# A change to a kernel

A Trainium2 kernel in Tile for eight cores. Each change is traced through the code before it is run; then its result is given, and at the end why.

## The inputs

From the reference program:

~~~python
D_MODEL = 1024
BATCH = 1
SEQ = 512
DEPTH = 2
GRID_W = 64
HEAD_DIM = 64
EPS = 1e-6
NA_HEADS = 6
NA_WIN_H = 8
NA_WIN_W = 16
A_WIDTH = NA_HEADS * HEAD_DIM
MLA_HEADS = 6
MLA_Q_RANK = 256
MLA_KV_RANK = 128
MLA_NOPE = 64
MLA_ROPE = 32
MLA_QK = MLA_NOPE + MLA_ROPE
MLA_V = 64
B_WIDTH = MLA_HEADS * MLA_V
ROPE_THETA = 10000.0
Q_BLOCK = 128
CONV_GROUPS = 4
CONV_CH = CONV_GROUPS * HEAD_DIM
CONV_W = 3
C_WIDTH = CONV_CH
D_MIX = A_WIDTH + B_WIDTH + C_WIDTH
IN_SIZES = (A_WIDTH, A_WIDTH, A_WIDTH, MLA_Q_RANK, MLA_KV_RANK, MLA_ROPE, C_WIDTH, C_WIDTH, C_WIDTH)
IN_COLS = sum(IN_SIZES)
N_EXPERTS = 16
EXPERT_FF = 1024
CAPACITY_FACTOR = 2
kernel_name = 'hybrid_natten_mla_shortconv_ec_moe'
_drawn_inputs = setup_float32
def setup_float32(seed: int = 0) -> dict:
    key = jax.random.key(0)
    ks = jax.random.split(key, 22)
    f32 = jnp.float32
    def nrm(k, shape, scale):
        return jax.random.normal(k, shape, f32) * scale
    def gain(k, shape):
        return 1.0 + 0.05 * jax.random.normal(k, shape, f32)
    res_scale = (2 * DEPTH) ** -0.5
    return {
        'x': nrm(ks[0], (BATCH, SEQ, D_MODEL), 1.0),
        'norm_mix': gain(ks[1], (DEPTH, D_MODEL)),
        'w_in': nrm(ks[2], (DEPTH, D_MODEL, IN_COLS), D_MODEL ** -0.5),
        'q_norm_a': gain(ks[3], (DEPTH, HEAD_DIM)),
        'k_norm_a': gain(ks[4], (DEPTH, HEAD_DIM)),
        'rpb': nrm(ks[5], (DEPTH, NA_HEADS, 2 * NA_WIN_H - 1, 2 * NA_WIN_W - 1), 0.1),
        'cq_norm': gain(ks[6], (DEPTH, MLA_Q_RANK)),
        'w_uq': nrm(ks[7], (DEPTH, MLA_Q_RANK, MLA_HEADS * MLA_QK), MLA_Q_RANK ** -0.5),
        'ckv_norm': gain(ks[8], (DEPTH, MLA_KV_RANK)),
        'w_ukv': nrm(ks[9], (DEPTH, MLA_KV_RANK, MLA_HEADS * (MLA_NOPE + MLA_V)), MLA_KV_RANK ** -0.5),
        'q_norm_b': gain(ks[10], (DEPTH, MLA_QK)),
        'k_norm_b': gain(ks[11], (DEPTH, MLA_QK)),
        'conv_w': nrm(ks[12], (DEPTH, CONV_W, CONV_CH), CONV_W ** -0.5),
        'out_norm': gain(ks[13], (DEPTH, D_MIX)),
        'w_out': nrm(ks[14], (DEPTH, D_MIX, D_MODEL), D_MIX ** -0.5 * res_scale),
        'norm_ffn': gain(ks[15], (DEPTH, D_MODEL)),
        'w_router': nrm(ks[16], (DEPTH, D_MODEL, N_EXPERTS), D_MODEL ** -0.5),
        'b_router': nrm(ks[17], (DEPTH, N_EXPERTS), 0.01),
        'w_gate': nrm(ks[18], (DEPTH, N_EXPERTS, D_MODEL, EXPERT_FF), D_MODEL ** -0.5),
        'w_up': nrm(ks[19], (DEPTH, N_EXPERTS, D_MODEL, EXPERT_FF), D_MODEL ** -0.5),
        'w_down': nrm(ks[20], (DEPTH, N_EXPERTS, EXPERT_FF, D_MODEL), EXPERT_FF ** -0.5),
    }
def setup_float32(seed=0):
    import zlib
    import numpy as np
    out = dict(_drawn_inputs(seed))
    spreads = {}
    factors = {'b_router': 22.387}
    for name, (base, spread) in spreads.items():
        noise = np.random.default_rng([zlib.crc32(name.encode()), seed]).standard_normal(out[name].shape)
        drawn = base * np.exp(spread * noise) if base else spread * noise
        out[name] = jnp.asarray(drawn.astype(out[name].dtype))
    for name, factor in factors.items():
        out[name] = (out[name] * factor).astype(out[name].dtype)
    return out
def setup_inputs():
    return {k: jnp.asarray(v).astype(jnp.bfloat16) for k, v in setup_float32(0).items()}
~~~

## The kernel

This version passes the check below. Parts that the changes do not touch are left out, as marked.

~~~python
import ml_dtypes
import numpy as np
import concourse.bass as bass
from concourse import mybir
F32 = mybir.dt.float32
BF = mybir.dt.bfloat16
ALU = mybir.AluOpType
AF = mybir.ActivationFunctionType
AX = mybir.AxisListType
ALL = ("core_a", "core_b", "hbm")
GROUPS = [list(range(8))]
NEG = -30000.0
EPS = 1e-6
NRING = 12
def input_shard_spec():
    s = (None, ALL, None, None)
    return {"w_gate": s, "w_up": s, "w_down": s, "conv_w": (None, None, ALL)}
def _consts():
    bfd = ml_dtypes.bfloat16
    p = np.arange(128)
    hi, lo = p // 64, p % 64
    ident = np.eye(128, dtype=np.float32)
# ... lines 23 to 32 left out
    J = (lo[:, None] == lo[None, :]).astype(np.float32)
    M0 = J * (hi[:, None] == 0)
    M1 = J * (hi[:, None] == 1)
    BO = (hi[:, None] == hi[None, :]).astype(np.float32)
    I2 = (lo[:, None] == np.arange(64)[None, :]).astype(np.float32)
    R = np.arange(8)
# ... lines 39 to 48 left out
    T = np.arange(4)[None, :] * 128 + p[:, None]
# ... lines 50 to 59 left out
def bc(ap, n):
    return ap.unsqueeze(len(ap.shape)).to_broadcast(list(ap.shape) + [n])
def kernel(tc, ins, outs):
    nc = tc.nc
    V, A, G, SP = nc.vector, nc.scalar, nc.gpsimd, nc.sync
# ... lines 65 to 72 left out
    hd = pid % 6
    cvD = [nc.dram_tensor(f"cvD{l}", [8, 32, 64], BF) for l in range(2)]
    def dap(name, off, dims):
        return bass.AP(ins[name], off, dims)
    def sync_dep(a, b):
        tc.add_manual_dep(a.ins, b.ins.name, mybir.DependencyInfo(mybir.DependencyClass.Sync, mybir.DependencyReason.DATA), reason="pace")
    with tc.sbuf_pool(name="sb", bufs=1) as sb, tc.sbuf_pool(name="wk", bufs=2) as wk, tc.sbuf_pool(name="f2p", bufs=4) as f2p, tc.sbuf_pool(name="rg", bufs=NRING) as rg, tc.psum_pool(name="pp", bufs=7) as pp, tc.psum_pool(name="pw", bufs=1) as pw:
        def ps(dt=F32):
            return pp.tile([128, 512 if dt == F32 else 1024], dt, name="ps", tag="ps")
        def f2(name):
            return f2p.tile([128, 512], F32, name=name, tag="f2")
        stream = []
        depth = [2]
        def wdma(out, in_):
            d = SP.dma_start(out=out, in_=in_)
            stream.append(d)
            if len(stream) > depth[0]:
                sync_dep(d, stream[-1 - depth[0]])
            return d
        ring = {}
# ... lines 93 to 98 left out
        def load_unit(u):
            w = rg.tile([128, 8, 512], BF, name="ring", tag="ring")
# ... lines 101 to 127 left out
            return ds
        def prefetch(n, gate=None):
            for _ in range(n):
                if nxt[0] < len(units):
                    ds = load_unit(units[nxt[0]])
                    if gate is not None:
                        for d in ds[:4]:
                            sync_dep(d, gate)
                        gate = None
                    nxt[0] += 1
        A.preload_act_table_set("natural_log_exp_and_others")
        xb = sb.tile([128, 512], BF, name="xb")
        xv = ins["x"][0].rearrange("(r n c) (h f) -> n h c r f", r=8, n=8, c=8, h=2)
        cf = sb.tile([128, cf_np.shape[1]], F32, name="cf")
        grow = sb.tile([128, 2, 2, 512], BF, name="grow")
        cbf = sb.tile([128, cbf_np.shape[1]], BF, name="cbf")
        A.dma_start(out=xb[0:64, :], in_=xv[bass.ds(pid, 1), 0].squeeze(0))
        A.dma_start(out=xb[64:128, :], in_=xv[bass.ds(pid, 1), 1].squeeze(0))
# ... lines 146 to 149 left out
        prm = sb.tile([32, 128], BF, name="prm")
        V.memset(prm[:], 0.0)
        prefetch(1)
        w16 = sb.tile([8, 2, 6, 248], BF, name="w16", tag="bigB")
        for l in range(2):
            SP.dma_start(out=w16[:, l], in_=dap("rpb", l * 2790, [[31, 8], [465, 6], [1, 248]]))
        oneh = sb.tile([8, 56], BF, name="oneh")
        SP.dma_start(out=oneh[:], in_=oneh_d[:, :])
        prefetch(1, gd)
        prc = sb.tile([6, 128], BF, name="prc")
        pq = sb.tile([128, 6], F32, name="pq")
        G.dma_start(out=prc[0:4, :], in_=ins["cq_norm"][:, :].rearrange("l (h p) -> (l h) p", p=128))
        G.dma_start(out=prc[4:6, :], in_=ins["ckv_norm"][:, :])
        wuq_b = sb.tile([128, 2, 2, 96], BF, name="wuq_b")
        for l in range(2):
            G.dma_start(out=wuq_b[:, l], in_=ins["w_uq"][l].rearrange("(k p) c -> p k c", p=128)[:, :, bass.ds(hd * 96, 96)])
        wukv = sb.tile([128, 2, 128], BF, name="wukv")
# ... lines 167 to 170 left out
        ropg = sb.tile([128, 2, 2, 32], BF, name="ropg")
        mask = sb.tile([128, 4, 256], BF, name="mask", tag="mask")
        prg = sb.tile([12, 128], BF, name="prg")
        def mid_params(gate):
            d = A.dma_start(out=prm[14:20, 0:32], in_=ins["conv_w"][:, :, :].rearrange("l t c -> (l t) c"))
            sync_dep(d, gate)
            A.dma_start(out=prm[20:24, :], in_=dap("out_norm", 768, [[1024, 2], [128, 2], [1, 128]]))
            d = SP.dma_start(out=rot[:, 0:256].rearrange("p (b c) -> p b c", b=4), in_=rot_d[:, :, :])
            sync_dep(d, gate)
            for i, nm in enumerate(("q_norm_b", "k_norm_b")):
                SP.dma_start(out=ropg[:, i], in_=dap(nm, 64, [[0, 128], [96, 2], [1, 32]]))
            SP.dma_start(out=mask[:], in_=mask_d[:, :, :])
        brow = sb.tile([128, 2, 16], BF, name="brow")
        wr = sb.tile([128, 2, 8, 16], BF, name="wr")
        idxrow = f2("idxrow")
        def late_params(gate):
            d = SP.dma_start(out=cf[:, 136:], in_=cf_d[:, 136:])
            sync_dep(d, gate)
            for l in range(2):
                for z in range(2):
                    SP.dma_start(out=prg[6 * l:6 * l + 6, z * 64:z * 64 + 64], in_=dap("out_norm", l * 1024 + z * 384, [[64, 6], [1, 64]]))
            SP.dma_start(out=brow[:], in_=dap("b_router", 0, [[0, 128], [16, 2], [1, 16]]))
            for l in range(2):
                SP.dma_start(out=wr[:, l], in_=ins["w_router"][l].rearrange("(k p) e -> p k e", p=128))
            for h in range(2):
                SP.dma_start(out=grow[h * 64:(h + 1) * 64, 1], in_=dap("norm_ffn", h * 512, [[0, 64], [1024, 2], [1, 512]]))
            SP.dma_start(out=idxrow[:], in_=idxrow_d[:, :])
        J = cf[:, 0:128]
        neps, sqn, e1, e64, e96, e256, e384, ec1 = (cf[:, 128 + i:129 + i] for i in range(8))
        identf = cf[:, 136:264]
        BO = cf[:, 264:392]
        M = [cf[:, 392:520], cf[:, 520:648]]
# ... lines 203 to 209 left out
        x = sb.tile([128, 512], F32, name="x")
        def allgather(out_ap, in_ap, pat, key="repeat"):
            with tc.collective(replica_groups=GROUPS, shared_outs=[out_ap], sems=1) as cc:
                inc = cc.remote_dma_broadcast_einops(out_ap, in_ap, remote_sem=cc.sems[0], **{key: pat})
                cc.wait_inc(cc.sems[0], inc if isinstance(inc, int) else 16, acquire=[out_ap])
        def rsq(out, in_, bias, scale=1.0):
            A.activation(out, in_, AF.Ln, bias=bias, scale=scale)
            return A.activation(out, out, AF.Exp, scale=-0.5)
        wps = pw.tile([128, 512], F32, name="warm")
# ... lines 219 to 221 left out
        class PE:
            @staticmethod
            def matmul(*a, **k):
                lastpe[0] = nc.tensor.matmul(*a, **k)
                return lastpe[0]
            @staticmethod
            def transpose(*a, **k):
                lastpe[0] = nc.tensor.transpose(*a, **k)
                return lastpe[0]
        T = PE
        def warm(n, after=None):
            with tc.issue_after(lastpe[0].ins):
                for i in range(n):
                    w = nc.tensor.matmul(wps[:], lhsT=ident, rhs=grow[:, 0].rearrange("p l f -> p (l f)")[:, 0:512], start=True, stop=True)
                    if after is not None and i == 0:
                        sync_dep(w, after)
            lastpe[0] = w
        def norm(gi, l, x):
            junk = wk.tile([128, 512], BF, name="junk", tag="junk")
            ss = wk.tile([128, 2], F32, name="ss", tag="ss")
            p = ps()
            np_ = 2 if (gi == 0 and l) else 1
            for h in range(np_):
                o = slice(h * 512 // np_, (h + 1) * 512 // np_)
                A.activation(junk[:, o], x[:, o], AF.Square, scale=1.0 / 32.0, accum_out=ss[:, h:h + 1])
                T.matmul(p[:, 0:1], lhsT=J, rhs=ss[:, h:h + 1], start=(h == 0), stop=(h == np_ - 1))
            if gi or l:
                warm(5)
            r = wk.tile([128, 1], F32, name="r", tag="r")
            rsq(r[:], p[:, 0:1], e1)
            hn = sb.tile([128, 512], BF, name="hn", tag="hn")
            V.scalar_tensor_tensor(out=hn[:], in0=x[:], scalar=r[:], in1=grow[:, gi, l, :], op0=ALU.mult, op1=ALU.mult)
            pt = ps(BF)
            for c in range(4):
                T.transpose(pt[:, c * 128:(c + 1) * 128], hn[:, c * 128:(c + 1) * 128], ident)
            hT = sb.tile([128, 4, 128], BF, name="hT", tag="hT")
            hTop[0] = V.tensor_copy(hT[:].rearrange("p c t -> p (c t)"), pt[:, 0:512])
            warm(2)
            return hn, hT
        def softmax(S, n, lsum, j):
            nm = wk.tile([128, 1], F32, name="nm", tag="nm")
            V.tensor_reduce(out=nm[:], in_=S[:, 0:n], axis=AX.X, op=ALU.max, negate=True)
            P = wk.tile([128, 512], BF, name="P", tag="P", bufs=3)
            lastexp[0] = A.activation(P[:, 0:n], S[:, 0:n], AF.Exp, bias=nm[:], accum_out=lsum[:, j:j + 1])
            return P
        X = sb.tile([128, 256], BF, name="Xc")
        V.memset(X[64:128, 0:128], 0.0)
        kTa = sb.tile([64, 640], BF, name="kTa")
        V.memset(kTa[:, 0:64], 0.0)
        V.memset(kTa[:, 576:640], 0.0)
        vx = sb.tile([128, 4, 64], BF, name="vx")
        V.memset(vx[0:64, 3], 0.0)
        V.memset(vx[64:128, 0], 0.0)
        up = sb.tile([32, 528], BF, name="up")
        V.memset(up[:, 0:1], 0.0)
        V.memset(up[:, 527:528], 0.0)
        pc = sb.tile([128, 32], F32, name="pc")
        pg = sb.tile([128, 12], F32, name="pg")
        gka = sb.tile([64, 2], F32, name="gka")
        gkb = sb.tile([96, 2], F32, name="gkb")
        gcv = sb.tile([128, 4], F32, name="gcv")
        dgw = sb.tile([32, 6, 32], BF, name="dgw")
        bob = sb.tile([128, 128], BF, name="bob")
        oneb = sb.tile([128, 128], BF, name="oneb")
        nind = sb.tile([128, 2], BF, name="nind")
        rope = sb.tile([128, 2, 2, 4, 64], F32, name="rope")
        wuq = sb.tile([128, 2, 2, 128], BF, name="wuq")
        w16t = sb.tile([8, 2, 47, 8], BF, name="w16t")
        V.memset(w16t[:], 0.0)
        biasM = sb.tile([128, 2, 4, 256], BF, name="biasM")
        tau = sb.tile([128, 8, 512], BF, name="tau")
        def derive_a():
            pt = ps(BF)
            T.transpose(pt[:, 0:6], prc[:], ident[0:6, 0:6])
            V.tensor_copy(pq[:], pt[:, 0:6])
            for l in range(2):
                for k in range(2):
                    A.activation(wuq[:, l, k, 0:96], wuq_b[:, l, k, :], AF.Copy, scale=pq[:, 2 * l + k:2 * l + k + 1])
                A.activation(wukv[:, l], wukv[:, l], AF.Copy, scale=pq[:, 4 + l:5 + l])
            wq4 = wuq[:].rearrange("p l k c -> p (l k) c")
            V.tensor_copy(wq4[:, :, 96:112], wq4[:, :, 80:96])
            V.tensor_copy(wq4[:, :, 112:128], wq4[:, :, 64:80])
        def derive_b():
            pt = ps(BF)
            T.transpose(pt[:, 0:32], prm[:], ident[0:32, 0:32])
            V.tensor_copy(pc[:], pt[:, 0:32])
            V.tensor_tensor(out=gka[:], in0=pc[0:64, 6:8], in1=pc[0:64, 8:10], op=ALU.mult)
            V.tensor_scalar(out=gka[:], in0=gka[:], scalar1=8.0, scalar2=None, op0=ALU.mult)
            V.memset(gkb[:], 96.0 ** 0.5)
            V.tensor_tensor(out=gkb[0:64, :], in0=pc[0:64, 10:12], in1=pc[0:64, 12:14], op=ALU.mult)
            V.tensor_scalar(out=gkb[0:64, :], in0=gkb[0:64, :], scalar1=96.0 ** 0.5, scalar2=None, op0=ALU.mult)
            V.tensor_scalar(out=gcv[:], in0=pc[:, 20:24], scalar1=16.0, scalar2=None, op0=ALU.mult)
            for t in range(3):
                G.tensor_tensor(out=dgw[:, t], in0=ident[0:32, 0:32], in1=pc[0:32, 14 + t:15 + t].to_broadcast([32, 32]), op=ALU.mult)
        def derive_rope(E, l):
            rv = rot[:, 0:256].rearrange("p (b c) -> p b c", b=4)
            if True:
                for i in range(2):
                    for o0, o1, i0, i1 in ((0, 32, 0, 32), (32, 48, 16, 32), (48, 64, 0, 16)):
                        E.tensor_tensor(out=rope[:, i, l, :, o0:o1], in0=rv[:, :, o0:o1], in1=ropg[:, i, l, i0:i1].unsqueeze(1).to_broadcast([128, 4, i1 - i0]), op=ALU.mult)
        def derive_c():
            pt = ps(BF)
            T.transpose(pt[:, 0:12], prg[:], ident[0:12, 0:12])
            V.tensor_scalar(out=pg[:], in0=pt[:, 0:12], scalar1=384.0 ** 0.5, scalar2=None, op0=ALU.mult)
            V.tensor_copy(bob[:], BO)
            V.memset(oneb[:], 1.0)
            for e in range(2):
                V.tensor_scalar(out=nind[:, e:e + 1], in0=M[e][:, 0:1], scalar1=0.0, scalar2=None, op0=ALU.mult)
                V.memset(nind[e * 64:e * 64 + 64, e:e + 1], -1.0)
        def derive_d():
            for t in range(3, 6):
                G.tensor_tensor(out=dgw[:, t], in0=ident[0:32, 0:32], in1=pc[0:32, 14 + t:15 + t].to_broadcast([32, 32]), op=ALU.mult)
        def derive_bias(l):
            V.tensor_copy(w16t[:, l, 8:39], w16[:, l, bass.ds(hd, 1), :].squeeze(1).rearrange("p (k o) -> p o k", k=8))
            pb = ps()
            for i in range(4):
                for g in range(4):
                    c = 4 * g + i
                    T.matmul(pb[32 * g:32 * g + 32, 0:256], lhsT=oneh[:, 24 - 8 * i:56 - 8 * i], rhs=w16t[:, l, 15 - c:47 - c, :].rearrange("p o k -> p (o k)"), start=(i == 0), stop=(i == 3), tile_position=(0, 32 * g))
            return pb
        def derive_mask(l, pb):
            V.tensor_tensor(out=biasM[:, l], in0=mask[:], in1=pb[:, 0:256].unsqueeze(1).to_broadcast([128, 4, 256]), op=ALU.add)
        def derive_tau():
            for R in range(8):
                V.tensor_scalar(out=tau[:, R, :], in0=idxrow[:], scalar1=idxcol[:, R:R + 1], scalar2=-1e-36, op0=ALU.is_lt, op1=ALU.mult)
        for l in range(2):
            wl, wn = ring["lat", l], ring["na", l]
            hn, hT = norm(0, l, Xp if l else xb)
            with tc.issue_after(hTop[0].ins):
                V.tensor_copy(x[:], Xp[:] if l else xb[:])
            agT = sb.tile([128, 8, 4, 128], BF, name="agT", tag="bigA")
            allgather(agT[:].rearrange("p r c t -> p r (c t)"), hT[:].rearrange("p c t -> p (c t)"), "R p f -> S p R f")
            def hk(k):
                return hT[:, k % 4, (k // 4) * 64:(k // 4) * 64 + 64]
            def ak(R, k):
                return agT[:, R, k % 4, (k // 4) * 64:(k // 4) * 64 + 64]
            if l == 0:
                mid_params(hTop[0])
            P3 = ps()
            for k in range(8):
                T.matmul(P3[0:64, 0:256], lhsT=hk(k), rhs=wl[:, k, 0:256], start=(k == 0), stop=(k == 7))
                T.matmul(P3[64:128, 128:288], lhsT=hk(k), rhs=wl[:, k, 256:416], start=(k == 0), stop=(k == 7))
            if l:
                warm(5)
            else:
                pb0 = derive_bias(0)
            st = wk.tile([128, 1], F32, name="st", tag="st")
            junk = wk.tile([128, 512], BF, name="junk", tag="junk")
            A.activation(junk[0:64, 0:256], P3[0:64, 0:256], AF.Square, accum_out=st[0:64, :])
            A.activation(junk[64:128, 0:128], P3[64:128, 128:256], AF.Square, accum_out=st[64:128, :])
            V.tensor_copy(X[64:128, 0:32], P3[64:128, 256:288])
            rc_ = wk.tile([128, 1], F32, name="rc_", tag="rc_")
            rco = rsq(rc_[:], st[:], neps)
            V.tensor_scalar(out=X[0:64, :], in0=P3[0:64, 0:256], scalar1=rc_[0:64, :], scalar2=sqn[0:64, :], op0=ALU.mult, op1=ALU.mult)
            V.tensor_scalar(out=X[64:128, 128:256], in0=P3[64:128, 128:256], scalar1=rc_[64:128, :], scalar2=sqn[64:128, :], op0=ALU.mult, op1=ALU.mult)
            pt = ps(BF)
            for c in range(2):
                T.transpose(pt[:, c * 128:(c + 1) * 128], X[:, c * 128:(c + 1) * 128], ident)
            cT = sb.tile([128, 256], BF, name="cT", tag="cT")
            V.tensor_copy(cT[:], pt[:, 0:256])
            if l:
                warm(8)
            else:
                derive_rope(V, 0)
                with tc.issue_after(rco.ins):
                    derive_a()
            agL = sb.tile([128, 8, 2, 128], BF, name="agL", tag="agL")
            allgather(agL[:].rearrange("p r c t -> p r (c t)"), cT[:], "R p f -> S p R f")
            PA, PV = ps(), ps()
            for b in range(4):
                for k in range(8):
                    for g in range(2):
                        m = T.matmul(PA[g * 64:g * 64 + 64, b * 128:b * 128 + 128], lhsT=ak(2 * b + g, k), rhs=wn[:, k, 0:128], start=(k == 0), stop=(k == 7))
                        if b == 2 and k == g == 0:
                            gate = m
            for b in range(4):
                for k in range(8):
                    for g in range(2):
                        T.matmul(PV[g * 64:g * 64 + 64, b * 128:b * 128 + 64], lhsT=ak(2 * b + g, k), rhs=wn[:, k, 128:192], start=(k == 0), stop=(k == 7))
            if l == 0:
                late_params(gate)
            prefetch(6 if l else 5, gate)
            sqa = f2("sqa")
            A.activation(sqa[:], PA[:], AF.Square)
            ssa = wk.tile([128, 8], F32, name="ssa", tag="ssa")
            V.tensor_reduce(out=ssa[:], in_=sqa[:].rearrange("p (j c) -> p j c", j=8), axis=AX.X, op=ALU.add)
            ra_ = wk.tile([128, 8], F32, name="ra_", tag="ra_")
            rsq(ra_[:], ssa[:], e64)
            ah = sb.tile([128, 8, 64], BF, name="ah", tag="ah")
            aho = V.tensor_tensor(out=ah[:], in0=PA[:].rearrange("p (j c) -> p j c", j=8), in1=bc(ra_[:], 64), op=ALU.mult)
            PQ, PK = ps(), ps()
            for b in range(4):
# ... lines 414 to 425 left out
            qTa = sb.tile([64, 512], BF, name="qTa", tag="qTa")
            A.activation(kTa[:, 64:576], pta[0:64, 512:1024], AF.Copy, scale=gka[:, l:l + 1])
            V.tensor_copy(qTa[:], pta[0:64, 0:512])
            if l == 0:
                with tc.issue_after(aho.ins):
                    derive_mask(0, pb0)
            SA = [ps(), ps()]
# ... lines 433 to 436 left out
            PC = ps()
# ... lines 438 to 440 left out
            vN = sb.tile([128, 4, 2, 64], BF, name="vN", tag="vN")
            qk = sb.tile([128, 2, 4, 96], BF, name="qk", tag="qk")
            rp = f2("rp")
            rpv = rp[:].rearrange("p (i b c) -> p i b c", i=2, b=4)
            ssb = wk.tile([128, 8], F32, name="ssb", tag="ssb")
# ... lines 446 to 456 left out
            rb = wk.tile([128, 8], F32, name="rb", tag="rb")
# ... lines 458 to 472 left out
            qTb = sb.tile([96, 512], BF, name="qTb", tag="qTb")
            kTb = sb.tile([96, 512], BF, name="kTb", tag="kTb")
# ... lines 475 to 480 left out
            lsum = wk.tile([128, 8], F32, name="lsum", tag="lsum")
            O = ps()
            SM = [None] * 4
            def smla(b):
                SM[b] = ps()
                T.matmul(SM[b][:, :], lhsT=qTb[:, b * 128:b * 128 + 128], rhs=kTb[:], start=True, stop=True)
            smla(0)
            smla(1)
            nma = wk.tile([128, 4], F32, name="nma", tag="nma")
# ... lines 490 to 498 left out
            for b in range(4):
                P = wk.tile([128, 256], BF, name="Pa", tag="Pa", bufs=4)
# ... lines 501 to 508 left out
            for h in range(2):
                PT = wk.tile([128, 2, 2, 128], BF, name="PTa", tag="PTa")
# ... lines 511 to 515 left out
            for b in range(4):
                PT = PTs[b // 2]
                T.matmul(O[:, b * 128:b * 128 + 64], lhsT=PT[:, b % 2, 0, :], rhs=vN[:, b, 0, :], start=True, stop=False)
                T.matmul(O[:, b * 128:b * 128 + 64], lhsT=PT[:, b % 2, 1, :], rhs=vx[:, b, :], start=False, stop=True)
            def tp(b):
                if b % 2 == 0:
                    ptm[0] = ps(BF)
                z = b % 2 * 512
                for c in range(4):
                    T.transpose(ptm[0][:, z + c * 128:z + (c + 1) * 128], Ps[b][:, c * 128:(c + 1) * 128], ident)
                PT = wk.tile([128, 4, 128], BF, name="PT", tag="PT")
                if b % 2:
                    A.copy(PT[:].rearrange("p c t -> p (c t)"), ptm[0][:, z:z + 512])
                else:
                    V.tensor_copy(PT[:].rearrange("p c t -> p (c t)"), ptm[0][:, z:z + 512])
                return PT
            def om(b, PT):
                for c in range(4):
                    T.matmul(O[:, b * 128 + 64:b * 128 + 128], lhsT=PT[:, c, :], rhs=vN[:, c, 1, :], start=(c == 0), stop=(c == 3))
# ... lines 535 to 538 left out
            PY = ps()
            for t in range(3):
                T.matmul(PY[32:64, :], lhsT=dgw[:, 3 * l + t, :], rhs=up[:, 8 * t:8 * t + 512], start=(t == 0), stop=(t == 2), tile_position=(0, 32))
            om(0, Pm[0])
            Ps.append(softmax(SM[3], 512, lsum, 7))
            om(1, Pm[1])
            yb = sb.tile([32, 512], BF, name="yb", tag="yb")
            ybo = V.tensor_tensor(out=yb[:], in0=PY[32:64, :], in1=ccs[32:64, :], op=ALU.mult)
            allgather(cvD[l][:, :, :], yb[:].rearrange("p (s f) -> p s f", s=8), "R p S f -> S R p f", key="rearrange")
            yv = sb.tile([128, 2, 64], BF, name="yv", tag="yv")
            G.dma_start(out=yv[:], in_=cvD[l][:, :, :].rearrange("(h j) p f -> (j p) h f", h=2))
            for b in (2, 3):
                om(b, tp(b))
            if l == 0:
                with tc.issue_after(ybo.ins):
                    derive_c()
            linv = wk.tile([128, 8], F32, name="linv", tag="linv")
            V.reciprocal(out=linv[:], in_=lsum[:])
            o = sb.tile([128, 4, 128], BF, name="o", tag="o")
            V.tensor_tensor(out=o[:].rearrange("p b (i c) -> p (b i) c", i=2), in0=O[:].rearrange("p (j c) -> p j c", j=8), in1=bc(linv[:], 64), op=ALU.mult)
            pt = ps(BF)
            for b in range(4):
                T.transpose(pt[:, b * 128:b * 128 + 128], o[:, b, :], ident)
            oT = sb.tile([128, 8, 64], BF, name="oT", tag="oT")
            V.tensor_copy(oT[:].rearrange("p s t -> p (s t)"), pt[:, 0:512])
            wo = [ring["out", l, dh] for dh in range(2)]
            Y = ps()
            T.matmul(Y[:, :], lhsT=identf, rhs=x[:], start=True, stop=False, skip_group_check=True)
            def outp(lt, kk, stop):
                for dh in range(2):
                    T.matmul(Y[dh * 64:dh * 64 + 64, :], lhsT=lt, rhs=wo[dh][:, kk, :], start=False, stop=stop, skip_group_check=True)
            ysq = wk.tile([128, 2, 64], BF, name="ysq", tag="ysq")
            A.activation(ysq[:], yv[:], AF.Square)
            pcv = ps()
            for h in range(2):
                T.matmul(pcv[:, 0:64], lhsT=oneb[:], rhs=ysq[:, h, :], start=(h == 0), stop=(h == 1))
            rcv = wk.tile([128, 64], F32, name="rcv", tag="rcv")
            rsq(rcv[:], pcv[:, 0:64], e256)
            yT = sb.tile([128, 2, 64], BF, name="yT", tag="yT")
            for h in range(2):
                V.scalar_tensor_tensor(out=yT[:, h, :], in0=yv[:, h, :], scalar=gcv[:, 2 * l + h:2 * l + h + 1], in1=rcv[:], op0=ALU.mult, op1=ALU.mult)
            rcO = sb.tile([128, 8, 64], BF, name="rcO", tag="rcO")
            allgather(rcO[:], oT[:], "R p S f -> S p R f", key="rearrange")
            sqo = wk.tile([128, 512], BF, name="junk", tag="junk")
            sqov = sqo[:, 0:384].rearrange("p (r t) -> p r t", r=6)
            gate = A.activation(sqov, rcO[:, 0:6, :], AF.Square)
            po = ps()
            for R in range(6):
                T.matmul(po[:, 0:64], lhsT=bob[:], rhs=sqov[:, R, :], start=(R == 0), stop=(R == 5))
            for h in range(2):
                outp(yT[:, h, :], 6 + h, False)
            ro = wk.tile([128, 64], F32, name="ro", tag="ro")
            rsq(ro[:], po[:, 0:64], e384)
            mO = sb.tile([128, 6, 64], BF, name="mO", tag="mO")
            og = f2("og")
            ogv = og[:, 0:384].rearrange("p (r t) -> p r t", r=6)
            V.tensor_tensor(out=ogv, in0=rcO[:, 0:6, :], in1=bc(pg[:, 6 * l:6 * l + 6], 64), op=ALU.mult)
            mop = V.tensor_tensor(out=mO[:], in0=ogv, in1=ro[:].unsqueeze(1).to_broadcast([128, 6, 64]), op=ALU.mult)
            prefetch(4, gate)
            for R in range(6):
                outp(mO[:, R, :], R, R == 5)
            warm(5)
            if l == 0:
                with tc.issue_after(mop.ins):
                    derive_tau()
                    derive_d()
            hn, hT = norm(1, l, Y)
            with tc.issue_after(hTop[0].ins):
                V.tensor_copy(x[:], Y[:])
            L = ps()
            for d in range(2):
                for k in range(8):
                    T.matmul(L[d * 64:d * 64 + 64, 0:16], lhsT=hk(k), rhs=wr[:, l, k, :], start=(k == 0), stop=(k == 7))
            warm(10)
            lg = wk.tile([128, 16], F32, name="lg", tag="lg")
            V.tensor_tensor(out=lg[:], in0=L[:, 0:16], in1=brow[:, l, :], op=ALU.add)
            nm = wk.tile([128, 1], F32, name="nm", tag="nm")
            V.tensor_reduce(out=nm[:], in_=lg[:], axis=AX.X, op=ALU.max, negate=True)
            ex = wk.tile([128, 8, 2], F32, name="ex", tag="ex")
            es = wk.tile([128, 1], F32, name="es", tag="es")
            A.activation(ex[:].rearrange("p s e -> p (s e)"), lg[:], AF.Exp, bias=nm[:], accum_out=es[:])
            rs = wk.tile([128, 1], F32, name="rs", tag="rs")
            V.reciprocal(out=rs[:], in_=es[:])
            affp = sb.tile([128, 8], F32, name="affp", tag="affp")
            for e in range(2):
                V.tensor_scalar(out=affp[e * 64:e * 64 + 64, :], in0=ex[e * 64:e * 64 + 64, :, e], scalar1=rs[e * 64:e * 64 + 64, :], scalar2=None, op0=ALU.mult)
            acol = sb.tile([128, 8], F32, name="acol", tag="acol")
            agH = sb.tile([128, 8, 512], BF, name="agH", tag="bigB")
            with tc.collective(replica_groups=GROUPS, shared_outs=[acol[:], agH[:]], sems=2) as cc:
                i0 = cc.remote_dma_broadcast_einops(acol[:], affp[:], remote_sem=cc.sems[0], rearrange="R p S -> S p R")
                i1 = cc.remote_dma_broadcast_einops(agH[:], hn[:], remote_sem=cc.sems[1], repeat="R p f -> S p R f")
                cc.wait_inc(cc.sems[0], i0, acquire=[acol[:]])
                cc.wait_inc(cc.sems[1], i1, acquire=[agH[:]])
            dgf = f2("dg")
            dg = dgf[:].rearrange("p (r t) -> p r t", r=8)
# ... lines 634 to 637 left out
            rk = sb.tile([128, 2, 8], F32, name="rk", tag="rk")
            G.tensor_copy(rk[:, :, 4:8], acol[:].rearrange("p (h r) -> p h r", h=2))
            D = ps()
            T.matmul(D[:, 0:32], lhsT=onesf, rhs=kc, start=True, stop=False, skip_group_check=True)
            Ds = sb.tile([128, 2, 2, 8], F32, name="Ds", tag="Ds")
            Sm = sb.tile([128, 8, 2, 64], BF, name="Sm", tag="Sm")
            def onehot(r0, r1):
                h = r0 // 4
                V.tensor_tensor(out=Sm[:, r0:r1], in0=iota.unsqueeze(1).unsqueeze(1).to_broadcast([128, r1 - r0, 2, 64]), in1=bc(Ds[:, h, :, r0 % 4:(r1 - 1) % 4 + 1].rearrange("p e r -> p r e"), 64), op=ALU.is_equal)
            def colsums(R, S0, S1):
                for S in range(S0, S1):
                    for d in range(2):
                        T.matmul(D[d * 64:d * 64 + 64, 0:32].rearrange("p (h e r) -> p h e r", h=2, e=2)[:, S // 4, :, S % 4], lhsT=cmp[:, (S - R) * 64:(S - R) * 64 + 64], rhs=nind[:], start=False, stop=False, skip_group_check=True)
            for R in range(8):
                n = 512 - 64 * R
                cmp = wk.tile([128, 512], BF, name="P", tag="P", bufs=3)
                rkop = V.scalar_tensor_tensor(out=cmp[:, 0:n], in0=A2[:, 64 * R:512], scalar=acol[:, R:R + 1], in1=tau[:, R, 64 * R:512], op0=ALU.subtract, op1=ALU.is_gt, accum_out=rk[:, R // 4, R % 4:R % 4 + 1])
                if R == 1:
                    gate = rkop
                if R < 4:
                    colsums(R, R + 1, 4)
                if R % 4 == 3:
                    h = R // 4
                    for e in range(2):
                        T.matmul(D[:, h * 16 + e * 8:h * 16 + e * 8 + 8], lhsT=M[e], rhs=rk[:, h, :], start=False, stop=True, skip_group_check=True)
                    (V.tensor_copy if h else A.copy)(Ds[:, h].rearrange("p e r -> p (e r)"), D[:, h * 16:h * 16 + 16])
                    if h:
                        onehot(4, 8)
                    else:
                        sd = sb.tile([128, 3, 2, 64], BF, name="sd", tag="sd")
                        for i in range(3):
                            for e in range(2):
                                A.activation(sd[:, i, e, :], iota, AF.Abs, scale=-1.0, bias=Ds[:, 0, e, i:i + 1])
                        A.activation(Sm[:, 0:3], sd[:], AF.Relu, scale=-1.0, bias=ec1)
                colsums(R, max(R + 1, 4), 8)
                if R == 5:
                    onehot(3, 4)
                if R in (0, 2):
                    warm(3, rkop)
            warm(3)
            depth[0] = 3
            prefetch(3 if l else 6, gate)
            depth[0] = 2
            abf = sb.tile([128, 8, 2], BF, name="abf", tag="abf")
            G.tensor_copy(abf[:].rearrange("p (h r) e -> p h e r", h=2), Ds[:, :, :, 4:8])
            xsT = sb.tile([128, 8, 128], BF, name="xsT", tag="xsT")
            Gp = [ps(), ps()]
            for c in range(4):
                for R in range(8):
                    for dh in range(2):
                        if True:
                            T.matmul(Gp[dh][:, c * 128:c * 128 + 128], lhsT=agH[dh * 64:dh * 64 + 64, R, c * 128:c * 128 + 128], rhs=Sm[dh * 64:dh * 64 + 64, R].rearrange("p e s -> p (e s)"), start=(R == 0), stop=(R == 7), skip_group_check=True)
            for c in range(2):
                A.copy(xsT[:, 2 * c:2 * c + 2, :].rearrange("p c t -> p (c t)"), Gp[0][:, 256 * c:256 * c + 256])
                V.tensor_copy(xsT[:, 4 + 2 * c:6 + 2 * c, :].rearrange("p c t -> p (c t)"), Gp[1][:, 256 * c:256 * c + 256])
            Hgu = {}
            for nm_ in ("w_gate", "w_up"):
                for q in range(2):
                    H = Hgu[nm_, q] = ps()
                    for i, k in enumerate((0, 1, 4, 5, 2, 3, 6, 7)):
                        for e in range(2):
                            T.matmul(H[e * 64:e * 64 + 64, :], lhsT=xsT[:, k, e * 64:e * 64 + 64], rhs=ring[nm_, l, e, q][:, k, :], start=(i == 0), stop=(i == 7))
            hg = [wk.tile([128, 512], BF, name="hg", tag="PT") for q in range(2)]
            for q in range(2):
                sg, vv = f2("sg"), f2("vv")
                A.activation(sg[:], Hgu["w_gate", q][:], AF.Exp, scale=-1.0)
                A.activation(sg[:], sg[:], AF.Ln, bias=ec1)
                A.activation(sg[:], sg[:], AF.Exp, scale=-1.0)
                V.tensor_tensor(out=vv[:], in0=sg[:], in1=Hgu["w_gate", q][:], op=ALU.mult)
                V.tensor_tensor(out=hg[q][:], in0=vv[:], in1=Hgu["w_up", q][:], op=ALU.mult)
            hTe = [sb.tile([128, 4, 128], BF, name="hTe", tag=t) for t in ("o", "oT")]
            Yp = [ps(), ps()]
            pth = ps(BF)
            def hidT(q):
                for c in range(4):
                    T.transpose(pth[:, q * 512 + c * 128:q * 512 + c * 128 + 128], hg[q][:, c * 128:c * 128 + 128], ident)
                for z, cp in enumerate((A.copy, V.tensor_copy)):
                    cp(hTe[q][:, 2 * z:2 * z + 2, :].rearrange("p c t -> p (c t)"), pth[:, q * 512 + z * 256:q * 512 + z * 256 + 256])
            def down(a, f0, f1):
                for f in range(f0, f1):
                    for e in range(2):
                        T.matmul(Yp[a][e * 64:e * 64 + 64, :], lhsT=hTe[f // 4][:, f % 4, e * 64:e * 64 + 64], rhs=ring["w_down", l, e, a][:, f, :], start=(f == 0), stop=(f == 7))
            hidT(0)
            pt = ps(BF)
            for R in range(8):
                T.transpose(pt[:, R * 64:R * 64 + 64], Sm[0:64, R].rearrange("p e s -> p (e s)"), ident[0:64, 0:64])
            STm = sb.tile([128, 8, 64], BF, name="STm", tag="STm")
            A.copy(STm[:].rearrange("p r t -> p (r t)"), pt[:, 0:512])
            gp = ps()
            for R in range(8):
                T.matmul(gp[:, 0:2], lhsT=Sm[0:64, R].rearrange("p e s -> p (e s)"), rhs=abf[0:64, R, :], start=(R == 0), stop=(R == 7))
            gc = sb.tile([128, 1], F32, name="gc", tag="gc")
            for e in range(2):
                V.tensor_scalar(out=gc[e * 64:e * 64 + 64, :], in0=gp[e * 64:e * 64 + 64, e:e + 1], scalar1=1.0, scalar2=None, op0=ALU.mult)
            down(0, 0, 4)
            hidT(1)
            down(0, 4, 8)
            ysg = sb.tile([128, 2, 512], BF, name="ysg", tag="ysg")
            cs = sb.tile([128, 2, 8, 256], BF, name="cs", tag="bigA")
            rc = sb.tile([128, 2, 8, 256], BF, name="rc", tag="bigB")
            def combine(a):
                for S2 in range(4):
                    C = ps()
                    for S in (2 * S2, 2 * S2 + 1):
                        for dh in range(2):
                            T.matmul(C[dh * 64:dh * 64 + 64, S % 2 * 256:S % 2 * 256 + 256], lhsT=STm[:, S, :], rhs=ysg[:, a, dh * 256:dh * 256 + 256], start=True, stop=True)
                    dst = cs[:, a, 2 * S2:2 * S2 + 2, :].rearrange("p s f -> p (s f)")
                    last = (V.tensor_copy if S2 % 2 else A.copy)(dst, C[:, :])
                allgather(rc[:, a], cs[:, a], "R p S f -> S p R f", key="rearrange")
                return last
            A.activation(ysg[:, 0], Yp[0][:, :], AF.Copy, scale=gc[:])
            down(1, 0, 4)
            if l == 0:
                derive_mask(1, derive_bias(1))
            combine(0)
            down(1, 4, 8)
            V.tensor_scalar(out=ysg[:, 1], in0=Yp[1][:, :], scalar1=gc[:], scalar2=None, op0=ALU.mult)
            last = combine(1)
            Xp = ps()
            T.matmul(Xp[:, :], lhsT=identf, rhs=x[:], start=True, stop=False, skip_group_check=True)
            warm(4, last)
            for a in range(2):
                o = slice(a * 256, a * 256 + 256)
                for R in range(8):
                    m = T.matmul(Xp[:, o], lhsT=ident, rhs=rc[:, a, R, :], start=False, stop=(R == 7), skip_group_check=True)
                if l:
                    (V.tensor_copy if a else A.copy)(xb[:, o], Xp[:, o])
            if l == 0:
                prefetch(2, m)
            warm(3)
        fin = sb.tile([64, 8, 2, 512], BF, name="fin", tag="bigA")
        with tc.collective(replica_groups=GROUPS, shared_outs=[fin[:]], sems=2) as cc:
            inc = [0, 0]
            for a in range(2):
                for h in range(2):
                    inc[a] += cc.remote_dma_broadcast_einops(fin[:, :, h, a * 256:a * 256 + 256], xb[h * 64:h * 64 + 64, a * 256:a * 256 + 256], remote_sem=cc.sems[a], repeat="R p f -> S p R f")
            for a in range(2):
                cc.wait_inc(cc.sems[a], inc[a], acquire=[fin[:, :, :, a * 256:a * 256 + 256]])
        ov = outs[0][0].rearrange("(r n c) f -> n c r f", r=8, n=8, c=8)
        for n in range(8):
            (SP, A, G)[n % 3].dma_start(out=ov[n], in_=fin[:, n].rearrange("p h f -> p (h f)"))
~~~

## The check

Each version is built for the chip and then run in the instruction-level simulator with its race detector on. The run must end, and the outputs must be finite and agree with the reference within bounds. A version can fail by a data race, a semaphore race, a deadlock, NaN or inf, wrong values, a read of memory that it has not written, or a refusal by the build. The simulator fills memory that was never written with NaN and refuses most reads of bytes that still belong to an earlier tile. Tile gives a tile its slot at its first write; tiles of one tag take their slots in the order in which the code first writes them, while other ready work may be reordered; a deadlock over slots is found when the kernel is built.

## Change 1, to the kernel above

~~~diff
--- before.py
+++ after.py
@@ -246,7 +246,7 @@
                 A.activation(junk[:, o], x[:, o], AF.Square, scale=1.0 / 32.0, accum_out=ss[:, h:h + 1])
                 T.matmul(p[:, 0:1], lhsT=J, rhs=ss[:, h:h + 1], start=(h == 0), stop=(h == np_ - 1))
             if gi or l:
-                warm(5)
+                warm(4)
             r = wk.tile([128, 1], F32, name="r", tag="r")
             rsq(r[:], p[:, 0:1], e1)
             hn = sb.tile([128, 512], BF, name="hn", tag="hn")
@@ -331,8 +331,9 @@
         def derive_d():
             for t in range(3, 6):
                 G.tensor_tensor(out=dgw[:, t], in0=ident[0:32, 0:32], in1=pc[0:32, 14 + t:15 + t].to_broadcast([32, 32]), op=ALU.mult)
+        def derive_w(l):
+            return V.tensor_copy(w16t[:, l, 8:39], w16[:, l, bass.ds(hd, 1), :].squeeze(1).rearrange("p (k o) -> p o k", k=8))
         def derive_bias(l):
-            V.tensor_copy(w16t[:, l, 8:39], w16[:, l, bass.ds(hd, 1), :].squeeze(1).rearrange("p (k o) -> p o k", k=8))
             pb = ps()
             for i in range(4):
                 for g in range(4):
@@ -364,6 +365,7 @@
             if l:
                 warm(5)
             else:
+                derive_w(0)
                 pb0 = derive_bias(0)
             st = wk.tile([128, 1], F32, name="st", tag="st")
             junk = wk.tile([128, 512], BF, name="junk", tag="junk")
@@ -383,6 +385,7 @@
                 warm(8)
             else:
                 derive_rope(V, 0)
+                derive_w(1)
                 with tc.issue_after(rco.ins):
                     derive_a()
             agL = sb.tile([128, 8, 2, 128], BF, name="agL", tag="agL")
@@ -400,7 +403,7 @@
                         T.matmul(PV[g * 64:g * 64 + 64, b * 128:b * 128 + 64], lhsT=ak(2 * b + g, k), rhs=wn[:, k, 128:192], start=(k == 0), stop=(k == 7))
             if l == 0:
                 late_params(gate)
-            prefetch(6 if l else 5, gate)
+            prefetch(5 if l else 4, gate)
             sqa = f2("sqa")
             A.activation(sqa[:], PA[:], AF.Square)
             ssa = wk.tile([128, 8], F32, name="ssa", tag="ssa")
@@ -560,10 +563,12 @@
             for b in range(4):
                 T.transpose(pt[:, b * 128:b * 128 + 128], o[:, b, :], ident)
             oT = sb.tile([128, 8, 64], BF, name="oT", tag="oT")
-            V.tensor_copy(oT[:].rearrange("p s t -> p (s t)"), pt[:, 0:512])
+            gate = V.tensor_copy(oT[:].rearrange("p s t -> p (s t)"), pt[:, 0:512])
+            prefetch(5, gate)
             wo = [ring["out", l, dh] for dh in range(2)]
             Y = ps()
             T.matmul(Y[:, :], lhsT=identf, rhs=x[:], start=True, stop=False, skip_group_check=True)
+            warm(5)
             def outp(lt, kk, stop):
                 for dh in range(2):
                     T.matmul(Y[dh * 64:dh * 64 + 64, :], lhsT=lt, rhs=wo[dh][:, kk, :], start=False, stop=stop, skip_group_check=True)
@@ -581,12 +586,13 @@
             allgather(rcO[:], oT[:], "R p S f -> S p R f", key="rearrange")
             sqo = wk.tile([128, 512], BF, name="junk", tag="junk")
             sqov = sqo[:, 0:384].rearrange("p (r t) -> p r t", r=6)
-            gate = A.activation(sqov, rcO[:, 0:6, :], AF.Square)
+            A.activation(sqov, rcO[:, 0:6, :], AF.Square)
             po = ps()
             for R in range(6):
                 T.matmul(po[:, 0:64], lhsT=bob[:], rhs=sqov[:, R, :], start=(R == 0), stop=(R == 5))
             for h in range(2):
                 outp(yT[:, h, :], 6 + h, False)
+            warm(3)
             ro = wk.tile([128, 64], F32, name="ro", tag="ro")
             rsq(ro[:], po[:, 0:64], e384)
             mO = sb.tile([128, 6, 64], BF, name="mO", tag="mO")
@@ -594,10 +600,9 @@
             ogv = og[:, 0:384].rearrange("p (r t) -> p r t", r=6)
             V.tensor_tensor(out=ogv, in0=rcO[:, 0:6, :], in1=bc(pg[:, 6 * l:6 * l + 6], 64), op=ALU.mult)
             mop = V.tensor_tensor(out=mO[:], in0=ogv, in1=ro[:].unsqueeze(1).to_broadcast([128, 6, 64]), op=ALU.mult)
-            prefetch(4, gate)
             for R in range(6):
                 outp(mO[:, R, :], R, R == 5)
-            warm(5)
+            warm(2)
             if l == 0:
                 with tc.issue_after(mop.ins):
                     derive_tau()
@@ -664,16 +669,16 @@
                     if h:
                         onehot(4, 8)
                     else:
-                        sd = sb.tile([128, 3, 2, 64], BF, name="sd", tag="sd")
-                        for i in range(3):
+                        sd = sb.tile([128, 2, 2, 64], BF, name="sd", tag="sd")
+                        for i in range(2):
                             for e in range(2):
                                 A.activation(sd[:, i, e, :], iota, AF.Abs, scale=-1.0, bias=Ds[:, 0, e, i:i + 1])
-                        A.activation(Sm[:, 0:3], sd[:], AF.Relu, scale=-1.0, bias=ec1)
+                        A.activation(Sm[:, 0:2], sd[:], AF.Relu, scale=-1.0, bias=ec1)
                 colsums(R, max(R + 1, 4), 8)
                 if R == 5:
-                    onehot(3, 4)
-                if R in (0, 2):
-                    warm(3, rkop)
+                    onehot(2, 4)
+                if R in (0, 1, 4, 6):
+                    warm(2, rkop)
             warm(3)
             depth[0] = 3
             prefetch(3 if l else 6, gate)
@@ -691,20 +696,30 @@
                 A.copy(xsT[:, 2 * c:2 * c + 2, :].rearrange("p c t -> p (c t)"), Gp[0][:, 256 * c:256 * c + 256])
                 V.tensor_copy(xsT[:, 4 + 2 * c:6 + 2 * c, :].rearrange("p c t -> p (c t)"), Gp[1][:, 256 * c:256 * c + 256])
             Hgu = {}
-            for nm_ in ("w_gate", "w_up"):
-                for q in range(2):
-                    H = Hgu[nm_, q] = ps()
-                    for i, k in enumerate((0, 1, 4, 5, 2, 3, 6, 7)):
-                        for e in range(2):
-                            T.matmul(H[e * 64:e * 64 + 64, :], lhsT=xsT[:, k, e * 64:e * 64 + 64], rhs=ring[nm_, l, e, q][:, k, :], start=(i == 0), stop=(i == 7))
+            def ffn(nm_, q, i0, i1):
+                if i0 == 0:
+                    Hgu[nm_, q] = ps()
+                H = Hgu[nm_, q]
+                for i in range(i0, i1):
+                    k = (0, 1, 4, 5, 2, 3, 6, 7)[i]
+                    for e in range(2):
+                        T.matmul(H[e * 64:e * 64 + 64, :], lhsT=xsT[:, k, e * 64:e * 64 + 64], rhs=ring[nm_, l, e, q][:, k, :], start=(i == 0), stop=(i == 7))
+            for q in range(2):
+                ffn("w_gate", q, 0, 8)
+            ffn("w_up", 0, 0, 8)
+            ffn("w_up", 1, 0, 6)
             hg = [wk.tile([128, 512], BF, name="hg", tag="PT") for q in range(2)]
-            for q in range(2):
+            def silu(q):
                 sg, vv = f2("sg"), f2("vv")
                 A.activation(sg[:], Hgu["w_gate", q][:], AF.Exp, scale=-1.0)
                 A.activation(sg[:], sg[:], AF.Ln, bias=ec1)
                 A.activation(sg[:], sg[:], AF.Exp, scale=-1.0)
                 V.tensor_tensor(out=vv[:], in0=sg[:], in1=Hgu["w_gate", q][:], op=ALU.mult)
-                V.tensor_tensor(out=hg[q][:], in0=vv[:], in1=Hgu["w_up", q][:], op=ALU.mult)
+                vvs.append(vv)
+            vvs = []
+            silu(0)
+            silu(1)
+            V.tensor_tensor(out=hg[0][:], in0=vvs[0][:], in1=Hgu["w_up", 0][:], op=ALU.mult)
             hTe = [sb.tile([128, 4, 128], BF, name="hTe", tag=t) for t in ("o", "oT")]
             Yp = [ps(), ps()]
             pth = ps(BF)
@@ -718,6 +733,8 @@
                     for e in range(2):
                         T.matmul(Yp[a][e * 64:e * 64 + 64, :], lhsT=hTe[f // 4][:, f % 4, e * 64:e * 64 + 64], rhs=ring["w_down", l, e, a][:, f, :], start=(f == 0), stop=(f == 7))
             hidT(0)
+            ffn("w_up", 1, 6, 8)
+            V.tensor_tensor(out=hg[1][:], in0=vvs[1][:], in1=Hgu["w_up", 1][:], op=ALU.mult)
             pt = ps(BF)
             for R in range(8):
                 T.transpose(pt[:, R * 64:R * 64 + 64], Sm[0:64, R].rearrange("p e s -> p (e s)"), ident[0:64, 0:64])
@@ -729,8 +746,8 @@
             gc = sb.tile([128, 1], F32, name="gc", tag="gc")
             for e in range(2):
                 V.tensor_scalar(out=gc[e * 64:e * 64 + 64, :], in0=gp[e * 64:e * 64 + 64, e:e + 1], scalar1=1.0, scalar2=None, op0=ALU.mult)
+            hidT(1)
             down(0, 0, 4)
-            hidT(1)
             down(0, 4, 8)
             ysg = sb.tile([128, 2, 512], BF, name="ysg", tag="ysg")
             cs = sb.tile([128, 2, 8, 256], BF, name="cs", tag="bigA")
@@ -743,16 +760,23 @@
                             T.matmul(C[dh * 64:dh * 64 + 64, S % 2 * 256:S % 2 * 256 + 256], lhsT=STm[:, S, :], rhs=ysg[:, a, dh * 256:dh * 256 + 256], start=True, stop=True)
                     dst = cs[:, a, 2 * S2:2 * S2 + 2, :].rearrange("p s f -> p (s f)")
                     last = (V.tensor_copy if S2 % 2 else A.copy)(dst, C[:, :])
-                allgather(rc[:, a], cs[:, a], "R p S f -> S p R f", key="rearrange")
                 return last
-            A.activation(ysg[:, 0], Yp[0][:, :], AF.Copy, scale=gc[:])
+            def gated(a):
+                A.activation(ysg[:, a, 0:256], Yp[a][:, 0:256], AF.Copy, scale=gc[:])
+                V.tensor_scalar(out=ysg[:, a, 256:512], in0=Yp[a][:, 256:512], scalar1=gc[:], scalar2=None, op0=ALU.mult)
+            gated(0)
             down(1, 0, 4)
-            if l == 0:
-                derive_mask(1, derive_bias(1))
             combine(0)
             down(1, 4, 8)
-            V.tensor_scalar(out=ysg[:, 1], in0=Yp[1][:, :], scalar1=gc[:], scalar2=None, op0=ALU.mult)
+            gated(1)
             last = combine(1)
+            if l == 0:
+                with tc.issue_after(last.ins):
+                    derive_mask(1, derive_bias(1))
+            with tc.collective(replica_groups=GROUPS, shared_outs=[rc[:]], sems=2) as cc:
+                inc = [cc.remote_dma_broadcast_einops(rc[:, a], cs[:, a], remote_sem=cc.sems[a], rearrange="R p S f -> S p R f") for a in range(2)]
+                for a in range(2):
+                    cc.wait_inc(cc.sems[a], inc[a], acquire=[rc[:, a]])
             Xp = ps()
             T.matmul(Xp[:, :], lhsT=identf, rhs=x[:], start=True, stop=False, skip_group_check=True)
             warm(4, last)
~~~

### Trace

1. Hunks in order.
- `norm`: `warm(5)` to `warm(4)`, PE writes to `wps` (tag warm, 1 bank).
- `derive_w(l)` split out of `derive_bias`: reads `w16` (tag bigB), writes `w16t[:, l, 8:39]`. Called for 0 before `derive_bias(0)`, for 1 after `derive_rope`.
- Prefetch counts: 6/5 to 5/4; 4 to 5, moved to the `oT` copy, which is the new `gate`.
- `warm(5)` after the first Y matmul, `warm(3)` after the conv `outp`, `warm(5)` to `warm(2)`.
- `sd` goes from 3 to 2 rows, `Sm[:, 0:2]` on ScalarE, `onehot(2, 4)`; warms at R in (0, 1, 4, 6).
- `ffn`, `silu`, split `w_up` q=1; `hidT(1)` before `down(0, 0, 4)`.
- `gated(a)` halves `ysg` between ScalarE and VectorE; mask work for layer 1 moved after `combine(1)` with `issue_after(last.ins)`; one collective with two semaphores for `rc`.

2. Do the bytes of `w16` still exist when `derive_w(1)` reads them? `w16` shares bigB with `agH` and `rc`, bufs 1. Both copies now stand in layer 0 ahead of `agH`, whose first write comes in the router collective. The release of `w16` depends on both copies, which need only the rpb load and the `w16t` memset. `derive_bias(1)` later reads `w16t[:, 1, 15-c:47-c]`: c=0 gives 15:47, c=15 gives 0:32. Rows 8:39 come from `derive_w(1)`, the rest from `V.memset(w16t[:], 0.0)`. Every byte has a writer earlier in the code.

3. Do the prefetch counts still supply each unit in time? Old: 1+1+5+4+6+2=19, then 6+4+3=13, 32 in all. New: 1+1+4+5+6+2=19, then 5+5+3=13, 32 in all. The unit order is in left-out lines; the names used show lat, na, two out, four gate, four up and four down, 16 a layer. If units are in order of use, 6 stand loaded at the first new gate in layer 0, including both out units (2, 3). At the second gate 11 are issued, as before. In layer 1, 24 replaces 25 at the first point and 29 matches after the second. `wo` of layer 1 is units 18 and 19: 18 from `prefetch(2, m)`, 19 in the group of five. The lookups `ring["out", l, dh]` find their keys.

4. Can a ring slot or the SP queue lock? With 12 slots, unit u needs u-12 free. Layer 0, units 6..10 need nothing freed. Layer 1, units 24..28 need 12..16: down of layer 0 and lat of layer 1, all used before `oT`. The gate is a VectorE copy of `pt`, which needs no SP transfer queued behind it: `late_params` is issued earlier and `yv` goes by `G`. The depth chain points only backward in `stream`. The removed gate on the `sqov` activation only delayed loads; ring reuse is tracked through the tile's own release. No cycle closes.

5. Does `Sm` stay fully written? For i in 0, 1 ScalarE fills `sd[:, i, e, :]` from `Ds[:, 0, e, i:i + 1]` and Relu writes rows 0 and 1. `onehot(2, 4)`: h=0, slice `2 % 4 : 3 % 4 + 1` = 2:4, shape [128, 2, 2, 64] on both inputs after the broadcasts. `onehot(4, 8)`: h=1, slice 0:4. Rows 0..7 each have one writer. Rows 2 and 3 use `is_equal`, the same 0/1 as relu(1-|d|) on integer ranks. At R=5 `Ds[:, 0]` was written at R=3. Both VectorE inputs start at partition 0, so the quadrant hang named in the Trainium skill, VectorE page, is not met.

6. Do the warms touch a live accumulation? `wps` is its own pool's bank; the Trainium skill on PSUM says that `first_mm` clears only the bank it writes. Y, D and `po` are other tiles. `warm(2, rkop)` waits on a VectorE op already traced; at R=6 its `lastpe` is the last colsum, S=7. `rkop` reads nothing that a warm matmul writes, since no reader of `wps` exists. This closes.

7. Is the split `w_up` group whole? `ffn("w_up", 1, 0, 6)` runs i=0..5, k=0,1,4,5,2,3, start at i=0. The rest runs i=6, 7, k=6, 7, stop at i=7. Between them `hidT(0)` writes transposes into `pth`, a different bank, so the bits of `Hgu["w_up", 1]` stay set. e=0 and e=1 write partitions 0:64 and 64:128, separate quadrants. `hg[1]` is computed after the final two.

8. Do engines wait in a ring here? PE: up q=1 first part, `hidT(0)` on `hg[0]`, up q=1 rest, `pt`, `gp`, `hidT(1)` on `hg[1]`. VectorE: `vv0`, `vv1`, `hg0`, the `hTe[0]` half, `hg1`. `hg0` needs gate 0 and up 0 only; `hg1` needs the rest of up 1, which needs only PE progress past `hidT(0)`. f2 slots: `sg0, vv0, sg1, vv1` are four in four buffers; `vv1` lives until `hg1` and the next f2 tile is `sqa` of layer 1. `vvs` is bound before `silu(0)`.

9. PSUM slots, first writes in order: Hg0, Hg1, Hu0, Hu1, `pth`, `pt`, `gp` are seven. `Yp[0]` is next: Hg0, Hg1 and Hu0 go free with `vv0`, `vv1`, `hg0`, none of which needs `Yp`. `Yp[1]`, then the C tiles, take slots of Hg1, Hu0, Hu1, `pt`, `gp`, `pth`. `Gp` and D end before, through `xsT` and `Ds`. `hidT(1)` writes `pth[:, 512:1024]` while the q=0 half may be read; same bank, and Tile serializes that pair. No lock appears.

10. `gated`: ScalarE reads `Yp[a][:, 0:256]`, VectorE `[256:512]` of one bank. The Trainium skill says that two readers of one bank collide, disjoint columns included. The bank tracker orders them, since both are accesses of one tile by two engines. The halves cover columns 0..511 of `ysg`; `gc` is written before, in both partition halves.

11. Late mask: `last` of `combine(1)` is S2=3, a VectorE copy. `issue_after` binds the VectorE add; matmuls are free. Does anything before `last` need the release of `mask` or `pb`? The printed code gives no second tile of tag mask, and left-out lines may. `pb` is first written after the last C and before Xp; its slot comes from C tiles already copied. `biasM[:, 1]` is read only in layer 1. The add depends on nothing behind it.

12. The merged collective: does each block wait for its own data? `inc[0]` pairs with `cc.sems[0]` and `rc[:, 0]`, `inc[1]` with `cc.sems[1]` and `rc[:, 1]`. A separate semaphore per transfer avoids mixed counts, as the Trainium skill on DMA asks. `shared_outs=[rc[:]]` covers both halves; `cs[:, a]` is fully written by S2=0..3, 512 columns each. The Xp matmuls read `rc[:, a, R]` after both acquires. `agH`'s last reads, the `Gp` matmuls, precede the slot's reuse.

13. Weighing: no step left a fault standing. The riskiest new accesses are the split `w_up` accumulation, closed by its own bank and `stop=(i == 7)`, and the two-engine read of `Yp[a]`, closed by the ordering of same-bank pairs. The residue is in left-out lines. The forecast is that the version passes.

Verdict before the run: it passes the check (chance of passing: 87 in 100).

### Result

The version passed the check.

## Why change 1 passed

A near version deadlocked:

~~~text
concourse.bass_interp.DeadlockException: Deadlock detected!
Tile agH_883 (needed by I-884, InstRemoteDMABroadcastHostgenTriggerAnt from kernel.py::629) is waiting for a slot of tag 'bigB' of pool 'sb' (bufs=1); all of that tag's slots are held by w16_135.
If the tiles on a line above must be live at the same time, raise bufs= for their tag or give some of them another tag.
Core 0, ins I-886, InstRemoteDMABroadcastHostgenTriggerAnt from kernel.py::630 deadlocked waiting for instruction I-884, InstRemoteDMABroadcastHostgenTriggerAnt from kernel.py::629 to complete in instruction I-886
[cut]
~~~

From that version to this one:

~~~diff
--- before.py
+++ after.py
@@ -332,6 +332,7 @@
             for t in range(3, 6):
                 G.tensor_tensor(out=dgw[:, t], in0=ident[0:32, 0:32], in1=pc[0:32, 14 + t:15 + t].to_broadcast([32, 32]), op=ALU.mult)
+        def derive_w(l):
+            return V.tensor_copy(w16t[:, l, 8:39], w16[:, l, bass.ds(hd, 1), :].squeeze(1).rearrange("p (k o) -> p o k", k=8))
         def derive_bias(l):
-            V.tensor_copy(w16t[:, l, 8:39], w16[:, l, bass.ds(hd, 1), :].squeeze(1).rearrange("p (k o) -> p o k", k=8))
             pb = ps()
             for i in range(4):
@@ -365,4 +366,5 @@
                 warm(5)
             else:
+                derive_w(0)
                 pb0 = derive_bias(0)
             st = wk.tile([128, 1], F32, name="st", tag="st")
@@ -384,4 +386,5 @@
             else:
                 derive_rope(V, 0)
+                derive_w(1)
                 with tc.issue_after(rco.ins):
                     derive_a()
~~~

The place that could most easily have broken is tag `bigB` (one slot), shared by `w16`, `agH` and `rc`. `agH` gets the slot only after the last read of `w16`. The copy for layer 1, `w16t[:, l, 8:39]` from `w16`, is that last read.

In the near version the copy stands inside `derive_bias(l)`, so `derive_mask(1, derive_bias(1))` traces it under `tc.issue_after(last.ins)`. `last` is the S2 = 3 evacuation, `V.tensor_copy`, on the same engine as the copy, so the copy must follow it. `last` depends through the experts on `agH`. That closes a ring: `agH` needs the slot of `w16`, and its release needs `last`. The message names the two tiles, not `last`: `agH_883`, needed by I-884, waits for `bigB`, "held by w16_135"; I-886 waits for I-884.

Here `derive_w(1)` does the copy early in layer 0, ahead of `agH` and outside that block, so only the mask add stays bound. Before the change the copy also stood late in the code, but under no `issue_after`, so likely it could be scheduled ahead of `agH`.

The rules come from the code (one slot), the message, and the language's statement that `issue_after` binds instructions on the same engine.

On a chip. No chip run of this version is shown, and a pass in the simulator leaves that open.

The trace in hindsight. Step 2 decided it: "The release of `w16` depends on both copies", and both stand before `agH`. It did not say that `issue_after(last.ins)` would have made a late copy circular; step 11 looked at that block only for the add, the matmuls, `mask`, `pb` and `biasM`. Step 13 ranked other accesses as riskier.

The recounted sums hold: 19 + 13 = 32 units before and after, seven PSUM tiles before `Yp[0]`.

Steps 3 and 4 assume the unit order, which is left out; step 11 rests partly on left-out lines for tag `mask` and on an unprinted reader of `biasM`; which freed slots step 9 gives `Yp[1]` and the C tiles is a guess. In the simulator the pass settles the doubts about slots, ring and collective.

To carry over. When a block is moved under `issue_after`, list every read it makes of tiles in one-slot tags, and check that the named instruction does not depend on the next tile of that tag.
